# A change to a kernel

A Trainium2 kernel in Tile. Each change is traced through the code before it is run; then its result is given, and at the end why.

## The inputs

From the reference program:

~~~python
D_MODEL = 1024
BATCH = 1
SEQ = 256
DEPTH = 2
CHUNK = 64
CONV_CH = 512
CONV_K = 31
RET_HEADS = 4
RET_DK = 64
RET_DV = 128
RET_QK_W = RET_HEADS * RET_DK
RET_V_W = RET_HEADS * RET_DV
MIX_W = CONV_CH + RET_V_W
IN_W = 2 * CONV_CH + 2 * RET_QK_W + 2 * RET_V_W
ROPE_BASE = 10000.0
D_FF = 3584
N_EXPERTS = 8
TOP_K = 2
MOE_BLOCK = 256
N_DENSE = (DEPTH + 1) // 2
N_MOE = DEPTH // 2
ALPHA = (2.0 * DEPTH) ** 0.25
BETA = (8.0 * DEPTH) ** -0.25
LN_EPS = 1e-5
kernel_name = 'hybrid_conv_retention_moe_block'
_drawn_inputs = setup_inputs
def setup_inputs(seed: int = 0) -> dict:
    key = jax.random.key(seed)
    ks = jax.random.split(key, 20)
    def nrm(k, shape, scale):
        return jax.random.normal(k, shape, jnp.float32) * scale
    return {
        'x': nrm(ks[0], (BATCH, SEQ, D_MODEL), 1.0),
        'w_in': nrm(ks[1], (DEPTH, D_MODEL, IN_W), D_MODEL ** -0.5),
        'w_out': nrm(ks[2], (DEPTH, MIX_W, D_MODEL), BETA * MIX_W ** -0.5),
        'conv_w': nrm(ks[3], (DEPTH, CONV_K, CONV_CH), CONV_K ** -0.5),
        'conv_b': nrm(ks[4], (DEPTH, CONV_CH), 0.02),
        'conv_ln_g': 1.0 + nrm(ks[5], (DEPTH, CONV_CH), 0.02),
        'conv_ln_b': nrm(ks[6], (DEPTH, CONV_CH), 0.02),
        'ret_gn_g': 1.0 + nrm(ks[7], (DEPTH, RET_V_W), 0.02),
        'ln1_g': 1.0 + nrm(ks[8], (DEPTH, D_MODEL), 0.02),
        'ln1_b': nrm(ks[9], (DEPTH, D_MODEL), 0.02),
        'ln2_g': 1.0 + nrm(ks[10], (DEPTH, D_MODEL), 0.02),
        'ln2_b': nrm(ks[11], (DEPTH, D_MODEL), 0.02),
        'dense_w1': nrm(ks[12], (N_DENSE, D_MODEL, D_FF), D_MODEL ** -0.5),
        'dense_w3': nrm(ks[13], (N_DENSE, D_MODEL, D_FF), D_MODEL ** -0.5),
        'dense_w2': nrm(ks[14], (N_DENSE, D_FF, D_MODEL), BETA * D_FF ** -0.5),
        'moe_router': nrm(ks[15], (N_MOE, D_MODEL, N_EXPERTS), D_MODEL ** -0.5),
        'moe_w1': nrm(ks[16], (N_MOE, N_EXPERTS, D_MODEL, D_FF), D_MODEL ** -0.5),
        'moe_w3': nrm(ks[17], (N_MOE, N_EXPERTS, D_MODEL, D_FF), D_MODEL ** -0.5),
        'moe_w2': nrm(ks[18], (N_MOE, N_EXPERTS, D_FF, D_MODEL), BETA * D_FF ** -0.5),
    }
def setup_inputs(seed=0):
    import zlib
    import numpy as np
    out = dict(_drawn_inputs(seed))
    spreads = {}
    factors = {'conv_b': 3.884, 'conv_ln_g': 4.613, 'conv_ln_b': 5.503, 'ret_gn_g': 6.316}
    for name, (base, spread) in spreads.items():
        noise = np.random.default_rng([zlib.crc32(name.encode()), seed]).standard_normal(out[name].shape)
        drawn = base * np.exp(spread * noise) if base else spread * noise
        out[name] = __import__('jax').numpy.asarray(drawn.astype(out[name].dtype))
    for name, factor in factors.items():
        out[name] = (out[name] * factor).astype(out[name].dtype)
    return out
~~~

## The kernel

This version passes the check below. Lines that stand in the diff are not repeated here, as marked.

~~~python
import math
from contextlib import ExitStack
import numpy as np
import concourse.bass as bass
import concourse.tile as tile
from concourse import mybir
from concourse.bass import ds
from concourse._compat import with_exitstack
F32 = mybir.dt.float32
F32R = mybir.dt.float32r
BF = mybir.dt.bfloat16
I32 = mybir.dt.int32
AF = mybir.ActivationFunctionType
ALU = mybir.AluOpType
AX = mybir.AxisListType
D, S, DEPTH = 1024, 256, 2
CH, CK = 512, 31
H, DK, DV = 4, 64, 128
DFF, NE = 3584, 8
ALPHA = (2.0 * DEPTH) ** 0.25
EPS = 1e-5
KD = D // 128
NT = S // 128
PAD = CK - 1
NB = DFF // 512
MIXU = 14
# ... lines 27 to 82 stand in the diff
        ve = sm.tile(shape, F32, tag="ve", name="ve")
        v.tensor_scalar(ve, var, EPS, None, op0=ALU.add)
# ... lines 85 to 163 stand in the diff
                v.tensor_tensor(t2[:, :, s, :], pv[:, :, 1 - s, :],
                                rott[:, t, 1, 32 * s:32 * s + 32].unsqueeze(1).to_broadcast([128, 8, 32]), op=ALU.mult)
            o = qk[:, t, :].rearrange("p (g d) -> p g d", g=8)
# ... lines 167 to 196 stand in the diff
                    c0 = 256 if j else 128 * t
                    pe.matmul(p[:, h, :], PT[:, h, c0:c0 + 128], vt[:, j, 128 * h:128 * h + 128],
                              start=(j == 0), stop=(j == t), skip_group_check=True)
            st = sm.tile([128, H, 6], F32, tag="gst", name="gst")
            mv = sm.tile([128, H, 2], F32, tag="gmv", name="gmv")
            for h in range(H):
# ... lines 203 to 310 stand in the diff
    gp.iota(ie, pattern=[[0, NT], [1, NE]], base=-NE, channel_multiplier=0, allow_small_or_imprecise_dtypes=True)
    row = cst.tile([128, 128], F32, name="row")
    gp.iota(row, pattern=[[0, 128]], base=0, channel_multiplier=1, allow_small_or_imprecise_dtypes=True)
    tri = cst.tile([128, 128], BF, name="tri")
# ... lines 315 to 330 stand in the diff
        return a.unsqueeze(2).to_broadcast([128, NT, NE])
    def best(src, n):
        m = mo.tile([128, NT], F32, name=f"m{n}")
        v.tensor_reduce(m, src, axis=AX.X, op=ALU.max)
        q = mo.tile([128, NT, NE], F32, name=f"q{n}")
        v.tensor_tensor(q, src, bc(m), op=ALU.is_equal)
        v.tensor_tensor(q, q, ie, op=ALU.mult)
        i = mo.tile([128, NT], F32, name=f"i{n}")
        v.tensor_reduce(i, q, axis=AX.X, op=ALU.min)
        s = mo.tile([128, NT, NE], F32, name=f"s{n}")
        v.tensor_tensor(s, ie, bc(i), op=ALU.is_equal)
        return m, s
    m1, s1 = best(L, 1)
    L2 = mo.tile([128, NT, NE], F32, name="L2")
    v.scalar_tensor_tensor(L2, s1, -3.0e38, L, op0=ALU.mult, op1=ALU.add)
    m2, s2 = best(L2, 2)
    sel = mo.tile([128, NT, NE], F32, name="sel")
# ... lines 348 to 363 stand in the diff
    pe.matmul(pr[:, 1, :], ones, selb[:, 0, :], start=False, stop=True, skip_group_check=True)
    pe.matmul(pr[:, 2, :], ones, selb[:, 0, :], start=False, stop=False, skip_group_check=True)
    pe.matmul(pr[:, 2, :], ones, selb[:, 1, :], start=False, stop=True, skip_group_check=True)
    rk = mo.tile([128, NT, NE], F32, name="rk")
    v.scalar_tensor_tensor(rk, pr[:, 0:2, :], 1.0, sel, op0=ALU.add, op1=ALU.mult)
    v.tensor_scalar(rk, rk, -1.0, None, op0=ALU.add)
    cnt = mo.tile([128, 1], F32, name="cnt")
# ... lines 371 to 446 stand in the diff
        nonlocal ys
        if b == 0:
            ys = new_y()
        down(hT, [wm[e, 6 * b + 4], wm[e, 6 * b + 5]], ys, b == 0, b == NB - 1)
        if b == NB - 1:
            combine(ys, got[e][1], lambda t: gate[:, t, e:e + 1])
    for e in range(NE):
        for b in range(NB):
            if e % 2 == 1 and b == 3 and e + 1 < NE:
                fetch(e + 1)
            a = up([wm[e, 6 * b], wm[e, 6 * b + 1]], got[e][0])
            if todo:
                hT = turn(todo[2])
            cc = up([wm[e, 6 * b + 2], wm[e, 6 * b + 3]], got[e][0])
# ... lines 461 to 466 stand in the diff
        with tc.If(most > WIN):
            rk2 = mo.tile([128, NT, NE], F32, name="rk2")
            v.tensor_scalar(rk2, rk, -float(WIN), None, op0=ALU.add)
            with tc.For_i(0, NE, 1) as e:
                rc = mo.tile([128, NT, 2], F32, name="rc")
# ... lines 472 to 490 stand in the diff
    half = DK // 2
    inv = (10000.0 ** (-np.arange(half) / half)).astype(f)
    ang = (i.astype(f)[:, None] * inv[None, :]).astype(np.float64)
    cos, sin = np.cos(ang), np.sin(ang)
    rot = np.stack([np.concatenate([cos, cos], 1), np.concatenate([-sin, sin], 1)], 1)
    rot = rot.reshape(NT, 128, 2, DK).transpose(1, 0, 2, 3)
    mask = np.zeros((128, H, 384))
    for h in range(H):
        lg = math.log1p(-(2.0 ** (-5.0 - h)))
        m = np.exp(lg * np.abs(i[:, None] - i[None, :])) * (i[:, None] // 64 <= i[None, :] // 64) * DK ** -0.5
        mask[:, h, :256] = m[:128, :]
        mask[:, h, 256:] = m[128:, 128:]
    return rot.astype(f), mask.astype(f), np.eye(128, dtype=f)
def _rows(w, n):
    K, F = w.shape
    return w.reshape(K // 128 // n, n, 128, F).transpose(0, 2, 1, 3)
def _layout(inp):
    c = np.ascontiguousarray
    x = inp["x"].reshape(S, D)
    units = []
    for l in range(DEPTH):
        wi, wo = inp["w_in"][l], inp["w_out"][l]
        glu = wi[:, :2 * CH].reshape(KD, 128, 2, 4, 128).transpose(3, 1, 0, 2, 4)
        units += [glu.reshape(4, 128, 2048)]
        for g in range(3):
            units += [_rows(wi[:, 1024 + 512 * g:1536 + 512 * g], 4).reshape(2, 128, 2048)]
        units += [_rows(wo, 2).reshape(4, 128, 2048)]
    w1, w3, w2 = inp["dense_w1"][0], inp["dense_w3"][0], inp["dense_w2"][0]
    nf = DFF // 128
    a = np.stack([w1.reshape(KD, 128, nf, 128), w3.reshape(KD, 128, nf, 128)], 3)
    a = a.transpose(2, 1, 0, 3, 4).reshape(nf // 2, 2, 128, 2048)
    b = _rows(w2, 2).reshape(nf // 2, 1, 128, 2048)
    units += [np.concatenate([a, b], 1).reshape(nf // 2 * 3, 128, 2048)]
    ws = np.concatenate(units, 0)
    m1, m3, m2 = inp["moe_w1"][0], inp["moe_w3"][0], inp["moe_w2"][0]
    def cols(m):
        return m.reshape(NE, 2, 4, 128, NB, 512).transpose(0, 4, 1, 3, 2, 5).reshape(NE, NB, 2, 128, 2048)
    d = m2.reshape(NE, NB, 2, 2, 128, D).transpose(0, 1, 2, 4, 3, 5).reshape(NE, NB, 2, 128, 2048)
    wm = np.concatenate([cols(m1), cols(m3), d], 2).reshape(NE, FFU, 128, 2048)
    col = []
    for l in range(DEPTH):
        p = [inp["conv_w"][l].reshape(CK, 4, 128).transpose(2, 1, 0).reshape(128, 4 * CK)]
        for n in ("conv_b", "conv_ln_g", "conv_ln_b", "ret_gn_g"):
            p.append(inp[n][l].reshape(4, 128).T)
        col.append(np.concatenate(p, 1))
    col = np.stack(col, 1)
    lnp = np.stack([np.stack([inp[f"ln{i}_g"][l], inp[f"ln{i}_b"][l]]) for l in range(DEPTH) for i in (1, 2)])
    rot, mask, eye = _consts()
    return {
        "xT": c(x.T.reshape(KD, 128, S).transpose(1, 0, 2)),
        "x": c(x.reshape(NT, 128, D).transpose(1, 0, 2)),
        "ws": c(ws), "wm": c(wm), "cols": c(col), "lnp": c(lnp),
        "router": c(inp["moe_router"][0].reshape(KD, 128, NE).transpose(1, 0, 2)),
        "ident": eye, "rot": c(rot), "mask": c(mask),
    }
def kernel(**inputs):
    import concourse.bacc as _bacc
    import concourse.tile as _tile
    from concourse.bass_utils import run_bass_kernel_spmd as _run
    nc = _bacc.Bacc("TRN2", target_bir_lowering=False, num_devices=1)
    arrays, args = {}, []
    for name, a in _layout({k: np.asarray(a) for k, a in inputs.items()}).items():
        arrays[f"in_{name}_dram"] = a
        args.append(nc.dram_tensor(f"in_{name}_dram", a.shape, mybir.dt.from_np(a.dtype), kind="ExternalInput").ap())
    args.append(nc.dram_tensor("out_0_dram", (S, D), F32, kind="ExternalOutput").ap())
    with _tile.TileContext(nc) as tc:
        tile_hybrid(tc, *args)
    r = _run(nc, [arrays], core_ids=[0])
    return r.results[0]["out_0_dram"].reshape(1, S, D)
~~~

## The check

Each version is built for the chip and then run in the instruction-level simulator with its race detector on. The run must end, and the outputs must be finite and agree with the reference within bounds. A version can fail by a data race, a semaphore race, a deadlock, NaN or inf, wrong values, a read of memory that it has not written, or a refusal by the build. The simulator fills memory that was never written with NaN and refuses most reads of bytes that still belong to an earlier tile. Tile gives a tile its slot at its first write; tiles of one tag take their slots in the order in which the code first writes them, while other ready work may be reordered; a deadlock over slots is found when the kernel is built.

## Change 1, to the kernel above

~~~diff
--- before.py
+++ after.py
@@ -27,56 +27,73 @@
 FFU = 42
 WIN = 128
 GENERAL = True
+RAW1, RAW2, RAW3 = 6, 2, 2
+CONV_OFF = -400
+QK_NATIVE = True
+V_NATIVE = False
+POOL_GLU = 2
+LATE = 4
 C_CW, C_CB, C_CG, C_CBB, C_GN = 0, 124, 128, 132, 136
 NPC = 140
 @with_exitstack
 def tile_hybrid(ctx: ExitStack, tc, xT_in, x_in, ws, wm, cols, lnp, router, ident_in, rot, mask_in, out):
     nc = tc.nc
     v, sc, pe, gp = nc.vector, nc.scalar, nc.tensor, nc.gpsimd
+    A = slice(None)
     cst = ctx.enter_context(tc.tile_pool(name="cst", bufs=1))
+    raw = ctx.enter_context(tc.tile_pool(name="raw", bufs=RAW1))
+    spl = ctx.enter_context(tc.tile_pool(name="spl", bufs=4))
+    sm = ctx.enter_context(tc.tile_pool(name="sm", bufs=2))
     main = ctx.enter_context(tc.tile_pool(name="main", bufs=1))
-    raw = ctx.enter_context(tc.tile_pool(name="raw", bufs=5))
-    spl = ctx.enter_context(tc.tile_pool(name="spl", bufs=3))
-    sm = ctx.enter_context(tc.tile_pool(name="sm", bufs=2))
+    p1 = tc.alloc_tile_pool(name="p1", bufs=1, side="right")
+    pools = [raw] * RAW1
+    count = [0]
     def f32(ap):
         return ap.bitcast(F32)
-    def split(shape, src, pool, tag, bufs=None):
+    def tok(t):
+        return slice(128 * t, 128 * t + 128)
+    def half(h):
+        return slice(512 * h, 512 * h + 512)
+    def split(shape, src, pool, tag, bufs=None, eng=None):
         hi = pool.tile(shape, F32R, tag=tag + "h", name=tag + "h", bufs=bufs)
         lo = pool.tile(shape, F32R, tag=tag + "l", name=tag + "l", bufs=bufs)
         sc.copy(hi, src)
-        v.tensor_tensor(lo, src, f32(hi), op=ALU.subtract)
+        (eng or v).tensor_tensor(lo, src, f32(hi), op=ALU.subtract)
         return hi, lo
-    def unit(src):
-        r = raw.tile([128, 2048], F32, tag="raw", name="raw")
-        nc.sync.dma_start(r, src)
-        return split([128, 2048], r, spl, "w")
+    def load(src, parts=1):
+        pool = pools[count[0] % len(pools)]
+        count[0] += 1
+        r = pool.tile([128, 2048], F32, tag="raw", name="raw")
+        n = 2048 // parts
+        for i in range(parts):
+            nc.sync.dma_start(r[:, n * i:n * i + n], src[:, n * i:n * i + n])
+        return r
+    def halves(src, parts=1, eng=None):
+        r = load(src, parts)
+        return [split([128, 1024], r[:, 1024 * i:1024 * i + 1024], spl, "w", eng=eng) for i in range(2)]
     def mm3(o, a, b, first, last):
         pe.matmul(o, a[0], b[0], start=first, stop=False, skip_group_check=True)
         pe.matmul(o, a[0], b[1], start=False, stop=False, skip_group_check=True)
         pe.matmul(o, a[1], b[0], start=False, stop=last, skip_group_check=True)
     def two(p, *idx):
         return (p[0][idx], p[1][idx])
-    p1 = tc.alloc_tile_pool(name="p1", bufs=1, side="right")
-    xh = p1.tile([128, KD, S], F32R, tag="xh", name="xh")
-    xl = p1.tile([128, KD, S], F32R, tag="xl", name="xl")
-    for q in range(2):
-        r = raw.tile([128, 2048], F32, tag="raw", name="raw")
-        rv = r[:, :1024].rearrange("p (k t) -> p k t", k=4)
-        nc.sync.dma_start(rv, xT_in[:, 4 * q:4 * q + 4, :])
-        sc.copy(xh[:, 4 * q:4 * q + 4, :], rv)
-        v.tensor_tensor(xl[:, 4 * q:4 * q + 4, :], rv, f32(xh[:, 4 * q:4 * q + 4, :]), op=ALU.subtract)
-    colt = cst.tile([128, DEPTH, NPC], F32, name="colt")
-    nc.scalar.dma_start(colt, cols)
+    def view(p, pattern, **kw):
+        return [w.rearrange(pattern, **kw) for w in p]
+    xh = p1.tile([128, KD, S], F32R, name="xh")
+    xl = p1.tile([128, KD, S], F32R, name="xl")
+    xf = p1.tile([128, KD, S], F32, name="xf")
+    x = main.tile([128, NT, D], F32, name="x")
+    X = (xh, xl)
+    for q in range(4):
+        k = slice(2 * q, 2 * q + 2)
+        nc.sync.dma_start(xf[:, k, :], xT_in[:, k, :])
+        sc.copy(xh[:, k, :], xf[:, k, :])
+        v.tensor_tensor(xl[:, k, :], xf[:, k, :], f32(xh[:, k, :]), op=ALU.subtract)
+    colt = p1.tile([128, DEPTH, NPC], F32, name="colt")
     ident = cst.tile([128, 128], F32, name="ident")
-    nc.scalar.dma_start(ident, ident_in)
-    rott = cst.tile([128, NT, 2, DK], F32, name="rott")
-    nc.scalar.dma_start(rott, rot)
-    mask = cst.tile([128, H, 384], F32, name="mask")
-    nc.scalar.dma_start(mask, mask_in)
-    x = p1.tile([128, NT, D], F32, tag="x", name="x")
-    nc.scalar.dma_start(x, x_in)
+    rott = p1.tile([128, NT, 2, DK], F32, name="rott")
+    mask = p1.tile([128, H, 384], F32, name="mask")
     rt = cst.tile([128, KD, NE], F32, name="rt")
-    nc.scalar.dma_start(rt, router)
     neghalf = cst.tile([128, 8], F32, name="neghalf")
     v.memset(neghalf, -0.5)
     def rsqrt(shape, var):
@@ -85,79 +102,97 @@
         rs = sm.tile(shape, F32, tag="rs", name="rs")
         gp.tensor_tensor(rs, ve, neghalf[:, :shape[1]], op=ALU.pow)
         return rs
-    def ln_tile(t, parts, x_old, x_new, gt):
-        s = main.tile([128, D], F32, tag="s", name="s", bufs=2)
+    def norm(o, src, st, shape):
+        mv = sm.tile([128, 2], F32, tag="mv", name="mv")
+        v.bn_aggr(mv, st)
+        rs = rsqrt([128, 1], mv[:, 1:2])
+        nm = sm.tile([128, 1], F32, tag="nm", name="nm")
+        v.scalar_tensor_tensor(nm, mv[:, 0:1], -1.0, rs, op0=ALU.mult, op1=ALU.mult)
+        sc.activation(o, src, AF.Identity, scale=rs[:, 0:1], bias=nm[:, 0:1])
+    def ln_tile(t, parts, x, gt):
+        s = x[:, t, :] if parts is None else p1.tile([128, D], F32, tag="s", name="s", bufs=2)
         st = sm.tile([128, 2, 6], F32, tag="st", name="st")
         for h in range(2):
-            sl = slice(512 * h, 512 * h + 512)
             if parts is None:
-                src = x_old[:, t, sl]
+                src = x[:, t, half(h)]
             else:
-                v.scalar_tensor_tensor(s[:, sl], x_old[:, t, sl], ALPHA, parts[h], op0=ALU.mult, op1=ALU.add)
-                src = s[:, sl]
+                v.scalar_tensor_tensor(s[:, half(h)], x[:, t, half(h)], ALPHA, parts[h], op0=ALU.mult, op1=ALU.add)
+                src = s[:, half(h)]
             v.bn_stats(st[:, h, :], src)
         mv = sm.tile([128, 2], F32, tag="mv", name="mv")
         v.bn_aggr(mv, st)
         rs = rsqrt([128, 1], mv[:, 1:2])
         for h in range(2):
-            sl = slice(512 * h, 512 * h + 512)
-            src = x_old[:, t, sl] if parts is None else s[:, sl]
-            v.scalar_tensor_tensor(s[:, sl], src, mv[:, 0:1], gt[:, 0, sl], op0=ALU.subtract, op1=ALU.mult)
-            v.scalar_tensor_tensor(x_new[:, t, sl], s[:, sl], rs[:, 0:1], gt[:, 1, sl], op0=ALU.mult, op1=ALU.add)
+            src = s[:, half(h)]
+            v.scalar_tensor_tensor(s[:, half(h)], src, mv[:, 0:1], gt[:, 0, half(h)], op0=ALU.subtract, op1=ALU.mult)
+            v.scalar_tensor_tensor(x[:, t, half(h)], s[:, half(h)], rs[:, 0:1], gt[:, 1, half(h)],
+                                   op0=ALU.mult, op1=ALU.add)
     def load_lnp(i):
         gt = main.tile([128, 2, D], F32, tag="gt", name="gt")
-        nc.scalar.dma_start(gt, bass.AP(tensor=lnp.tensor, offset=lnp.offset + i * 2 * D, ap=[[0, 128], [D, 2], [1, D]]))
+        nc.sync.dma_start(gt, bass.AP(tensor=lnp.tensor, offset=lnp.offset + i * 2 * D, ap=[[0, 128], [D, 2], [1, D]]))
         return gt
-    def to_xT(psum, x_new, want_t=True):
-        xh = p1.tile([128, KD, S], F32R, tag="xh", name="xh")
-        xl = p1.tile([128, KD, S], F32R, tag="xl", name="xl")
-        for k in range(0, KD, 2):
-            p = psum.tile([128, 2, S], F32, tag="wk", name="wk")
-            for t in range(NT):
-                for j in range(2):
-                    pe.transpose(p[:, j, 128 * t:128 * t + 128], x_new[:, t, 128 * (k + j):128 * (k + j) + 128], ident)
-            sc.copy(xh[:, k:k + 2, :], p)
-            v.tensor_tensor(xl[:, k:k + 2, :], p, f32(xh[:, k:k + 2, :]), op=ALU.subtract)
-        return xh, xl
-    def mixer(l, X, x, psum, mp):
-        gt = load_lnp(2 * l)
+    def turn_x(t, psum, parts, full):
+        for k in range(0, KD, 4):
+            p = psum.tile([128, 4, 128], F32, tag="wk", name="wk")
+            for j in range(4):
+                pe.transpose(p[:, j, :], x[:, t, 128 * (k + j):128 * (k + j) + 128], ident)
+            if parts:
+                sc.copy(xh[:, k:k + 4, tok(t)], p)
+                v.tensor_tensor(xl[:, k:k + 4, tok(t)], p, f32(xh[:, k:k + 4, tok(t)]), op=ALU.subtract)
+            if full:
+                sc.copy(xf[:, k:k + 4, tok(t)], p)
+    def mixer(l, psum, mp):
         c = colt[:, l, :]
-        u = mp.tile([128, 4, PAD + S], F32, tag="u", name="u")
+        u = mp.tile([128, 4, PAD + S], F32, name="u")
         v.memset(u[:, :, :PAD], 0.0)
-        cv = mp.tile([128, 4, S], F32, tag="cv", name="cv")
-        mh = mp.tile([128, 8, S], F32R, tag="mh", name="mh")
-        ml = mp.tile([128, 8, S], F32R, tag="ml", name="ml")
+        cv = mp.tile([128, 4, S], F32, name="cv")
+        cvp = [psum.tile([128, 2, S], F32, tag="acc", name="acc") for _ in range(2)]
+        m = mp.tile([128, 8, S], F32, name="m")
         base = l * MIXU
+        qk = mp.tile([128, NT, 512], F32, name="qk")
+        qkT = mp.tile([128, 2, 2, S], F32, name="qkT")
+        vt = mp.tile([128, NT, 512], F32, name="vt")
+        sgt = mp.tile([128, NT, 512], F32, name="sgt")
+        PT = mp.tile([128, H, 384], F32, name="PT")
+        rz = mp.tile([128, NT, 512], F32, name="rz")
+        cn = mp.tile([128, NT, CH], F32, name="cn")
         def conv(cc):
             w = colt[:, l, C_CW + cc * CK:C_CW + cc * CK + CK]
-            o = cv[:, cc, :]
+            o = cvp[cc // 2][:, cc % 2, :]
             v.tensor_scalar(o, u[:, cc, 0:S], w[:, 0:1], c[:, C_CB + cc:C_CB + cc + 1], op0=ALU.mult, op1=ALU.add)
             for k in range(1, CK):
                 v.scalar_tensor_tensor(o, u[:, cc, k:k + S], w[:, k:k + 1], o, op0=ALU.mult, op1=ALU.add)
-        for cc in range(4):
-            W = unit(ws[base + cc])
-            W = [w.rearrange("p (k a f) -> p k a f", k=KD, a=2) for w in W]
+            sc.copy(cv[:, cc, :], o)
+        def glu(cc):
+            W = [view(w, "p (k a f) -> p k a f", k=4, a=2) for w in halves(ws[base + cc], 2 if l == 0 and cc == 0 else 1, gp if cc >= POOL_GLU else None)]
             p = psum.tile([128, 2, S], F32, tag="wk", name="wk")
-            for a in range(2):
-                for k in range(KD):
-                    mm3(p[:, a, :], two(W, slice(None), k, a), two(X, slice(None), k), k == 0, k == KD - 1)
+            for i in range(2):
+                for a in range(2):
+                    for k in range(4):
+                        mm3(p[:, a, :], two(W[i], A, k, a), two(X, A, 4 * i + k), i == 0 and a == 0 and k == 0,
+                            i == 1 and k == 3)
             sg = mp.tile([128, S], F32, tag="sgl", name="sgl", bufs=2)
             sc.activation(sg, p[:, 1, :], AF.Sigmoid)
             v.tensor_tensor(u[:, cc, PAD:], p[:, 0, :], sg, op=ALU.mult)
-            with tc.high_priority(offset=-400):
+            with tc.high_priority(offset=CONV_OFF):
                 conv(cc)
-        def proj(g):
-            ps = [psum.tile([128, 512], F32, tag="wk", name="wk") for _ in range(NT)]
-            for q in range(2):
-                W = unit(ws[base + 4 + 2 * g + q])
-                W = [w.rearrange("p (k f) -> p k f", k=4) for w in W]
-                for t in range(NT):
-                    for k in range(4):
-                        mm3(ps[t], two(X, slice(None), 4 * q + k, slice(128 * t, 128 * t + 128)),
-                            two(W, slice(None), k), q == 0 and k == 0, q == 1 and k == 3)
-            return ps
-        qk = mp.tile([128, NT, 512], F32, tag="qk", name="qk")
-        for t, p in enumerate(proj(0)):
+        class Proj:
+            def __init__(self, g, native):
+                self.native = native
+                if native:
+                    W = [load(ws[base + 4 + 2 * g + q]) for q in range(2)]
+                    self.W = [w.rearrange("p (k f) -> p k f", k=4) for w in W]
+                else:
+                    self.W = [view(w, "p (k f) -> p k f", k=2) for q in range(2) for w in halves(ws[base + 4 + 2 * g + q], 1, gp)]
+            def run(self, t):
+                p = psum.tile([128, 512], F32, tag="wk", name="wk")
+                for k in range(KD):
+                    if self.native:
+                        pe.matmul(p, xf[:, k, tok(t)], self.W[k // 4][:, k % 4, :], start=k == 0, stop=k == KD - 1)
+                    else:
+                        mm3(p, two(X, A, k, tok(t)), two(self.W[k // 2], A, k % 2), k == 0, k == KD - 1)
+                return p
+        def rotary(t, p):
             pv = p.rearrange("p (g s d) -> p g s d", g=8, s=2)
             t2 = mp.tile([128, 8, 2, 32], F32, tag="t2", name="t2")
             for s in range(2):
@@ -167,30 +202,20 @@
             v.tensor_tensor(o, p.rearrange("p (g d) -> p g d", g=8),
                             rott[:, t, 0, :].unsqueeze(1).to_broadcast([128, 8, 64]), op=ALU.mult)
             v.tensor_tensor(qk[:, t, :], qk[:, t, :], t2.rearrange("p g s d -> p (g s d)"), op=ALU.add)
-        qkT = mp.tile([128, 2, 2, S], F32, tag="qkT", name="qkT")
-        for i in range(2):
-            p = psum.tile([128, 2, S], F32, tag="wk", name="wk")
-            for t in range(NT):
+        def turn_qk(t):
+            p = psum.tile([128, 2, 2, 128], F32, tag="wk", name="wk")
+            for i in range(2):
                 for hp in range(2):
-                    pe.transpose(p[:, hp, 128 * t:128 * t + 128],
-                                 qk[:, t, 256 * i + 128 * hp:256 * i + 128 * hp + 128], ident)
-            sc.copy(qkT[:, i], p)
-        vt = mp.tile([128, NT, 512], F32, tag="vt", name="vt")
-        for t, p in enumerate(proj(1)):
-            sc.copy(vt[:, t, :], p)
-        PT = mp.tile([128, H, 384], F32, tag="PT", name="PT")
-        for h in range(H):
+                    pe.transpose(p[:, i, hp, :], qk[:, t, 256 * i + 128 * hp:256 * i + 128 * hp + 128], ident)
+            sc.copy(qkT[:, :, :, tok(t)], p)
+        def scores(h):
             r0, hp = 64 * (h % 2), h // 2
             p = psum.tile([128, 512], F32, tag="wk", name="wk")
             pe.matmul(p[:, 0:256], qkT[r0:r0 + 64, 1, hp, 0:128], qkT[r0:r0 + 64, 0, hp, :], start=True, stop=True)
             pe.matmul(p[:, 256:384], qkT[r0:r0 + 64, 1, hp, 128:256], qkT[r0:r0 + 64, 0, hp, 128:256],
                       start=True, stop=True)
             v.tensor_tensor(PT[:, h, :], p[:, :384], mask[:, h, :], op=ALU.mult)
-        sgt = mp.tile([128, NT, 512], F32, tag="sgt", name="sgt")
-        for t, p in enumerate(proj(2)):
-            sc.activation(sgt[:, t, :], p, AF.Silu)
-        rz = mp.tile([128, NT, 512], F32, tag="rz", name="rz")
-        for t in range(NT):
+        def retain(t):
             p = psum.tile([128, H, DV], F32, tag="wk", name="wk")
             for h in range(H):
                 for j in range(t + 1):
@@ -203,108 +228,146 @@
                 v.bn_stats(st[:, h, :], p[:, h, :])
                 v.bn_aggr(mv[:, h, :], st[:, h, :])
             rs = rsqrt([128, H], mv[:, :, 1])
+            nm = sm.tile([128, H], F32, tag="gnm", name="gnm")
+            v.scalar_tensor_tensor(nm, mv[:, :, 0], -1.0, rs, op0=ALU.mult, op1=ALU.mult)
             for h in range(H):
-                v.tensor_scalar(rz[:, t, 128 * h:128 * h + 128], p[:, h, :], mv[:, h, 0:1], rs[:, h:h + 1],
-                                op0=ALU.subtract, op1=ALU.mult)
+                sc.activation(rz[:, t, 128 * h:128 * h + 128], p[:, h, :], AF.Identity, scale=rs[:, h:h + 1],
+                              bias=nm[:, h:h + 1])
             v.tensor_tensor(rz[:, t, :], rz[:, t, :], sgt[:, t, :], op=ALU.mult)
-        for k in range(0, 4, 2):
+        def turn_r(k):
             p = psum.tile([128, 2, S], F32, tag="wk", name="wk")
-            for t in range(NT):
-                for j in range(2):
-                    pe.transpose(p[:, j, 128 * t:128 * t + 128], rz[:, t, 128 * (k + j):128 * (k + j) + 128], ident)
             for j in range(2):
-                gcol = c[:, C_GN + k + j:C_GN + k + j + 1]
-                sc.activation(mh[:, 4 + k + j, :], p[:, j, :], AF.Copy, scale=gcol)
-                v.scalar_tensor_tensor(ml[:, 4 + k + j, :], p[:, j, :], gcol, f32(mh[:, 4 + k + j, :]),
-                                       op0=ALU.mult, op1=ALU.subtract)
-        M = (mh, ml)
-        acc = [[psum.tile([128, 512], F32, tag="acc", name="acc") for _ in range(2)] for _ in range(NT)]
-        def wout(q, first, last):
-            W = unit(ws[base + 10 + q])
-            W = [w.rearrange("p (m f) -> p m f", m=2) for w in W]
-            for t in range(NT):
-                for m in range(2):
-                    for h in range(2):
-                        mm3(acc[t][h], two(M, slice(None), 2 * q + m, slice(128 * t, 128 * t + 128)),
-                            two(W, slice(None), m, slice(512 * h, 512 * h + 512)), first and m == 0, last and m == 1)
-        wout(2, True, False)
-        wout(3, False, False)
-        cn = mp.tile([128, NT, CH], F32, tag="cn", name="cn")
-        for t in range(NT):
+                for t in range(NT):
+                    pe.transpose(p[:, j, tok(t)], rz[:, t, 128 * (k + j):128 * (k + j) + 128], ident)
+            for j in range(2):
+                sc.activation(m[:, 4 + k + j, :], p[:, j, :], AF.Copy, scale=c[:, C_GN + k + j:C_GN + k + j + 1])
+        acc = [[None, None], [None, None]]
+        Wo = [None] * 4
+        def wout(t, h, qs, first):
+            if acc[t][h] is None:
+                acc[t][h] = psum.tile([128, 512], F32, tag="acc", name="acc")
+            for q in qs:
+                if Wo[q] is None:
+                    Wo[q] = load(ws[base + 10 + q]).rearrange("p (m f) -> p m f", m=2)
+                for i in range(2):
+                    pe.matmul(acc[t][h], m[:, 2 * q + i, tok(t)], Wo[q][:, i, half(h)],
+                              start=first and q == qs[0] and i == 0, stop=not first and q == qs[-1] and i == 1,
+                              skip_group_check=True)
+        def conv_ln(t):
             p = psum.tile([128, CH], F32, tag="wk", name="wk")
             for k in range(4):
-                pe.transpose(p[:, 128 * k:128 * k + 128], cv[:, k, 128 * t:128 * t + 128], ident)
+                pe.transpose(p[:, 128 * k:128 * k + 128], cv[:, k, tok(t)], ident)
             st = sm.tile([128, 6], F32, tag="cst", name="cstt")
             v.bn_stats(st, p)
-            mv = sm.tile([128, 2], F32, tag="cmv", name="cmv")
-            v.bn_aggr(mv, st)
-            rs = rsqrt([128, 1], mv[:, 1:2])
-            v.tensor_scalar(cn[:, t, :], p, mv[:, 0:1], rs[:, 0:1], op0=ALU.subtract, op1=ALU.mult)
-        for k in range(0, 4, 2):
-            p = psum.tile([128, 2, S], F32, tag="wk", name="wk")
-            for t in range(NT):
-                for j in range(2):
-                    pe.transpose(p[:, j, 128 * t:128 * t + 128], cn[:, t, 128 * (k + j):128 * (k + j) + 128], ident)
-            sl = mp.tile([128, 2, S], F32, tag="sl", name="sl", bufs=2)
-            for j in range(2):
-                sc.activation(sl[:, j, :], p[:, j, :], AF.Silu, bias=c[:, C_CBB + k + j:C_CBB + k + j + 1],
-                              scale=c[:, C_CG + k + j:C_CG + k + j + 1])
-            sc.copy(mh[:, k:k + 2, :], sl)
-            v.tensor_tensor(ml[:, k:k + 2, :], sl, f32(mh[:, k:k + 2, :]), op=ALU.subtract)
-        wout(0, False, False)
-        wout(1, False, True)
-        x2 = p1.tile([128, NT, D], F32, tag="x", name="x")
-        for t in range(NT):
-            ln_tile(t, acc[t], x, x2, gt)
-        return x2
-    def dense(X, x, psum, dp):
+            norm(cn[:, t, :], p, st, None)
+        def turn_c(t):
+            p = psum.tile([128, 4, 128], F32, tag="wk", name="wk")
+            for k in range(4):
+                pe.transpose(p[:, k, :], cn[:, t, 128 * k:128 * k + 128], ident)
+            for k in range(4):
+                sc.activation(m[:, k, tok(t)], p[:, k, :], AF.Silu, bias=c[:, C_CBB + k:C_CBB + k + 1],
+                              scale=c[:, C_CG + k:C_CG + k + 1])
+        if l > 0:
+            QK = Proj(0, True)
+            rotary(0, QK.run(0))
+        for cc in range(4):
+            if l == 0 and cc == 0:
+                nc.sync.dma_start(colt, cols)
+                nc.sync.dma_start(rott, rot)
+                nc.sync.dma_start(ident, ident_in)
+            glu(cc)
+        if l == 0:
+            nc.sync.dma_start(mask, mask_in)
+            QK = Proj(0, QK_NATIVE)
+            rotary(0, QK.run(0))
+        rotary(1, QK.run(1))
+        V = Proj(1, V_NATIVE)
+        for t in range(NT):
+            p = V.run(t)
+            sc.copy(vt[:, t, :], p)
+            turn_qk(t)
+        for h in range(H):
+            scores(h)
+        G = Proj(2, False)
+        for t in range(NT):
+            p = G.run(t)
+            sc.activation(sgt[:, t, :], p, AF.Silu)
+        if l == 0:
+            nc.sync.dma_start(x, x_in)
+            nc.sync.dma_start(rt, router)
+        gt = load_lnp(2 * l)
+        for t in range(NT):
+            retain(t)
+        for k in (0, 2):
+            turn_r(k)
+        for h in range(2):
+            wout(0, h, (2, 3), True)
+        for t in range(NT):
+            conv_ln(t)
+        for h in range(2):
+            wout(1, h, (2, 3), True)
+        for t in range(NT):
+            turn_c(t)
+        for t in range(NT):
+            for h in range(2):
+                wout(t, h, (0, 1), False)
+            ln_tile(t, acc[t], x, gt)
+            if l == 0:
+                turn_x(t, psum, True, False)
+    def dense(psum, dp):
         gt = load_lnp(1)
         base = DEPTH * MIXU
+        nf = DFF // 128
         acc = [[psum.tile([128, 512], F32, tag="acc", name="acc") for _ in range(2)] for _ in range(NT)]
-        nf = DFF // 128
-        W2 = {}
-        def down(f, hp):
-            if f % 2 == 0:
-                W = unit(ws[base + f // 2 * 3 + 2])
-                W2[0] = [w.rearrange("p (m f) -> p m f", m=2) for w in W]
-            for t in range(NT):
-                for h in range(2):
-                    mm3(acc[t][h], two(hp, slice(None), slice(128 * t, 128 * t + 128)),
-                        two(W2[0], slice(None), f % 2, slice(512 * h, 512 * h + 512)), f == 0, f == nf - 1)
-        prev = None
+        W2, hs = {}, {}
+        def down(f, t, hs_=(0, 1)):
+            if f not in W2:
+                W = halves(ws[base + f // 2 * 3 + 2])
+                W2[f], W2[f + 1] = W
+            for h in hs_:
+                mm3(acc[t][h], two(hs[f], A, tok(t)), two(W2[f], A, half(h)), f == 0, f == nf - 1)
         for f in range(nf):
-            W = unit(ws[base + f // 2 * 3 + f % 2])
-            W = [w.rearrange("p (k a f) -> p k a f", k=KD, a=2) for w in W]
+            W = [view(w, "p (k a f) -> p k a f", k=4, a=2) for w in halves(ws[base + f // 2 * 3 + f % 2])]
             p = psum.tile([128, 2, S], F32, tag="wk", name="wk")
-            for a in range(2):
-                for k in range(KD):
-                    mm3(p[:, a, :], two(W, slice(None), k, a), two(X, slice(None), k), k == 0, k == KD - 1)
-            if prev is not None:
-                down(f - 1, prev)
+            for i in range(2):
+                for a in range(2):
+                    for k in range(4):
+                        mm3(p[:, a, :], two(W[i], A, k, a), two(X, A, 4 * i + k), i == 0 and a == 0 and k == 0,
+                            i == 1 and k == 3)
+            if 0 < f < nf - LATE + 1:
+                for t in range(NT):
+                    down(f - 1, t)
             sg = dp.tile([128, S], F32, tag="sg", name="sg", bufs=2)
             sc.activation(sg, p[:, 0, :], AF.Silu)
             hh = dp.tile([128, S], F32, tag="hh", name="hh", bufs=2)
             v.tensor_tensor(hh, p[:, 1, :], sg, op=ALU.mult)
-            prev = split([128, S], hh, dp, "hs", 2)
-        down(nf - 1, prev)
-        x2 = p1.tile([128, NT, D], F32, tag="x", name="x")
-        for t in range(NT):
-            ln_tile(t, acc[t], x, x2, gt)
-        return x2
+            hs[f] = split([128, S], hh, dp, "hs", LATE + 1)
+        for t in range(NT):
+            if t < NT - 1:
+                for f in range(nf - LATE, nf):
+                    down(f, t)
+            else:
+                for h in range(2):
+                    for f in range(nf - LATE, nf):
+                        down(f, t, (h,))
+            ln_tile(t, acc[t], x, gt)
+            turn_x(t, psum, True, True)
     with tc.tile_pool(name="ps1", bufs=4, space=bass.MemoryType.PSUM) as psum:
-        with tc.tile_pool(name="mp0", bufs=1, side="right") as mp:
-            x = mixer(0, (xh, xl), x, psum, mp)
-            X = to_xT(psum, x)
-        with tc.tile_pool(name="dp", bufs=1, side="right") as dp:
-            x = dense(X, x, psum, dp)
-            X = to_xT(psum, x)
-        with tc.tile_pool(name="mp1", bufs=1, side="right") as mp:
-            x = mixer(1, X, x, psum, mp)
-            X = to_xT(psum, x)
-    mo = ctx.enter_context(tc.tile_pool(name="mo", bufs=1))
-    pac = ctx.enter_context(tc.tile_pool(name="pac", bufs=4, space=bass.MemoryType.PSUM))
-    py = ctx.enter_context(tc.tile_pool(name="py", bufs=2, space=bass.MemoryType.PSUM))
-    ptp = ctx.enter_context(tc.tile_pool(name="ptp", bufs=2, space=bass.MemoryType.PSUM))
+        with tc.tile_pool(name="mp0", bufs=1, side="right", reuse_waits="tile") as mp:
+            mixer(0, psum, mp)
+        with tc.tile_pool(name="dp", bufs=1, side="right", reuse_waits="tile") as dp:
+            dense(psum, dp)
+        with tc.tile_pool(name="mp1", bufs=1, side="right", reuse_waits="tile") as mp:
+            mixer(1, psum, mp)
+        for t in range(NT):
+            turn_x(t, psum, False, True)
+    mo = ctx.enter_context(tc.tile_pool(name="mo", bufs=1, reuse_waits="tile"))
+    raw2 = ctx.enter_context(tc.tile_pool(name="raw2", bufs=RAW2, reuse_waits="tile"))
+    pools[:] = [raw] * RAW1 + [raw2] * RAW2
+    count[0] %= RAW1
+    pac = ctx.enter_context(tc.tile_pool(name="pac", bufs=4, space=bass.MemoryType.PSUM, reuse_waits="tile"))
+    py = ctx.enter_context(tc.tile_pool(name="py", bufs=2, space=bass.MemoryType.PSUM, reuse_waits="tile"))
+    ptp = ctx.enter_context(tc.tile_pool(name="ptp", bufs=2, space=bass.MemoryType.PSUM, reuse_waits="tile"))
     iota = cst.tile([128, 128], F32, name="iota")
     gp.iota(iota, pattern=[[1, 128]], base=0, channel_multiplier=0, allow_small_or_imprecise_dtypes=True)
     ie = cst.tile([128, NT, NE], F32, name="ie")
@@ -315,16 +378,10 @@
     v.tensor_tensor(tri, row, iota, op=ALU.is_lt)
     ones = cst.tile([128, 128], BF, name="ones")
     v.memset(ones, 1.0)
-    gt = load_lnp(3)
-    xn = split([128, NT, D], x, mo, "xn")
-    acc = mo.tile([128, NT, D], F32, name="accx")
-    v.tensor_scalar(acc, x, ALPHA, None, op0=ALU.mult)
-    rts = split([128, KD, NE], rt, mo, "rts")
     pl = ptp.tile([128, NT, NE], F32, tag="tp", name="pl")
     for t in range(NT):
         for k in range(KD):
-            mm3(pl[:, t, :], two(X, slice(None), k, slice(128 * t, 128 * t + 128)), two(rts, slice(None), k),
-                t == 0 and k == 0, t == NT - 1 and k == KD - 1)
+            pe.matmul(pl[:, t, :], xf[:, k, tok(t)], rt[:, k, :], start=k == 0, stop=k == KD - 1, skip_group_check=True)
     L = mo.tile([128, NT, NE], F32, name="L")
     v.tensor_copy(L, pl)
     def bc(a):
@@ -348,16 +405,6 @@
     v.tensor_tensor(sel, s1, s2, op=ALU.add)
     selb = mo.tile([128, NT, NE], BF, name="selb")
     v.tensor_copy(selb, sel)
-    g = mo.tile([128, 4, NT], F32, name="g")
-    v.tensor_tensor(g[:, 0], m2, m1, op=ALU.subtract)
-    sc.activation(g[:, 1], g[:, 0], AF.Exp)
-    v.tensor_scalar(g[:, 0], g[:, 1], 1.0, None, op0=ALU.add)
-    v.reciprocal(g[:, 2], g[:, 0])
-    v.tensor_tensor(g[:, 3], g[:, 1], g[:, 2], op=ALU.mult)
-    gate = mo.tile([128, NT, NE], F32, name="gate")
-    v.tensor_tensor(gate, s1, bc(g[:, 2]), op=ALU.mult)
-    v.tensor_tensor(s2, s2, bc(g[:, 3]), op=ALU.mult)
-    v.tensor_tensor(gate, gate, s2, op=ALU.add)
     pr = ptp.tile([128, NT + 1, NE], F32, tag="tp", name="pr")
     pe.matmul(pr[:, 0, :], tri, selb[:, 0, :], start=True, stop=True, skip_group_check=True)
     pe.matmul(pr[:, 1, :], tri, selb[:, 1, :], start=False, stop=False, skip_group_check=True)
@@ -371,76 +418,93 @@
     v.tensor_reduce(cnt, pr[:, 2, :], axis=AX.X, op=ALU.max)
     cnti = mo.tile([128, 1], I32, name="cnti")
     v.tensor_copy(cnti, cnt)
-    p1.release()
-    mo = ctx.enter_context(tc.tile_pool(name="mo2", bufs=1))
+    xn = [mo.tile([128, NT, D], F32R, name="xnh"), mo.tile([128, NT, D], F32R, name="xnl")]
+    for t in range(NT):
+        sc.copy(xn[0][:, t, :], x[:, t, :])
+        v.tensor_tensor(xn[1][:, t, :], x[:, t, :], f32(xn[0][:, t, :]), op=ALU.subtract)
     def gather(rk_of, n):
-        P = mo.tile([128, NT, n * 128], F32R, tag="P", name="P", bufs=2)
-        for i in range(n):
-            for t in range(NT):
+        P = mo.tile([128, NT, n * 128], F32R, tag="P", name="P")
+        for t in range(NT):
+            for i in range(n):
                 v.tensor_scalar(P[:, t, 128 * i:128 * i + 128], iota, rk_of(i, t), None, op0=ALU.is_equal)
-        gh = mo.tile([128, KD, n * 128], F32R, tag="gh", name="gh", bufs=2)
-        gl = mo.tile([128, KD, n * 128], F32R, tag="gl", name="gl", bufs=2)
+        gs = [[mo.tile([128, KD, 128], F32R, tag=tag, name=tag, bufs=3) for tag in ("gh", "gl")] for i in range(n)]
         for k in range(0, KD, 2):
-            p = ptp.tile([128, 2, n * 128], F32, tag="tp", name="pg")
+            p = ptp.tile([128, 2, n, 128], F32, tag="tp", name="pg")
             for j in range(2):
                 for t in range(NT):
                     for i in range(2):
-                        pe.matmul(p[:, j, :], xn[i][:, t, 128 * (k + j):128 * (k + j) + 128], P[:, t, :],
+                        pe.matmul(p[:, j, :, :], xn[i][:, t, 128 * (k + j):128 * (k + j) + 128], P[:, t, :],
                                   start=(j == 0 and t == 0 and i == 0), stop=(t == NT - 1 and i == 1),
                                   skip_group_check=True)
-            sc.copy(gh[:, k:k + 2, :], p)
-            v.tensor_tensor(gl[:, k:k + 2, :], p, f32(gh[:, k:k + 2, :]), op=ALU.subtract)
+            for i in range(n):
+                sc.copy(gs[i][0][:, k:k + 2, :], p[:, :, i, :])
+                v.tensor_tensor(gs[i][1][:, k:k + 2, :], p[:, :, i, :], f32(gs[i][0][:, k:k + 2, :]), op=ALU.subtract)
         PT = mo.tile([128, n, S], F32R, tag="PTx", name="PTx", bufs=2)
         p = ptp.tile([128, n, S], F32, tag="tp", name="pt")
         for i in range(n):
             for t in range(NT):
-                pe.transpose(p[:, i, 128 * t:128 * t + 128], f32(P[:, t, 128 * i:128 * i + 128]), ident)
+                pe.transpose(p[:, i, tok(t)], f32(P[:, t, 128 * i:128 * i + 128]), ident)
         sc.copy(PT, p)
-        return (gh, gl), PT
+        return gs, PT
     def combine(y, PT, gate_of):
-        ys = [split([128, 512], y[h], mo, f"y{h}", 1) for h in range(2)]
         for h in range(2):
+            ys = split([128, 512], y[h], mo2, "ys", 2)
             for t in range(NT):
                 p = ptp.tile([128, 512], F32, tag="tp", name="pc")
                 for i in range(2):
-                    pe.matmul(p, PT[:, 128 * t:128 * t + 128], ys[h][i], start=(i == 0), stop=(i == 1))
-                o = acc[:, t, 512 * h:512 * h + 512]
+                    pe.matmul(p, PT[:, tok(t)], ys[i], start=(i == 0), stop=(i == 1))
+                o = acc[:, t, half(h)]
                 v.scalar_tensor_tensor(o, p, gate_of(t), o, op0=ALU.mult, op1=ALU.add)
     def up(srcs, G):
         p = pac.tile([128, 512], F32, tag="ac", name="ac")
         for q in range(2):
-            W = unit(srcs[q])
-            W = [w.rearrange("p (k f) -> p k f", k=4) for w in W]
+            W = [view(w, "p (k f) -> p k f", k=2) for w in halves(srcs[q])]
             for k in range(4):
-                mm3(p, two(G, slice(None), 4 * q + k), two(W, slice(None), k), q == 0 and k == 0, q == 1 and k == 3)
+                mm3(p, two(G, A, 4 * q + k), two(W[k // 2], A, k % 2), q == 0 and k == 0, q == 1 and k == 3)
         return p
     def act(a, cc):
-        sg = mo.tile([128, 512], F32, tag="sg", name="sg", bufs=1)
+        sg = mo2.tile([128, 512], F32, tag="sg", name="sg", bufs=1)
         sc.activation(sg, a, AF.Silu)
-        hh = mo.tile([128, 512], F32, tag="hh", name="hh", bufs=2)
+        hh = mo2.tile([128, 512], F32, tag="hh", name="hh", bufs=2)
         v.tensor_tensor(hh, cc, sg, op=ALU.mult)
         return hh
     def turn(hh):
         p = ptp.tile([128, 4, 128], F32, tag="tp", name="ph")
         for j in range(4):
             pe.transpose(p[:, j, :], hh[:, 128 * j:128 * j + 128], ident)
-        return split([128, 4, 128], p, mo, "ht", 2)
+        return split([128, 4, 128], p, mo2, "ht", 2)
     def down(hT, srcs, y, first, last):
         for q in range(2):
-            W = unit(srcs[q])
-            W = [w.rearrange("p (m f) -> p m f", m=2) for w in W]
+            W = halves(srcs[q])
             for m in range(2):
                 for h in range(2):
-                    mm3(y[h], two(hT, slice(None), 2 * q + m), two(W, slice(None), m, slice(512 * h, 512 * h + 512)),
+                    mm3(y[h], two(hT, A, 2 * q + m), two(W[m], A, half(h)),
                         first and q == 0 and m == 0, last and q == 1 and m == 1)
     def new_y():
         return [py.tile([128, 512], F32, tag="y", name="y") for _ in range(2)]
     got = {}
     def fetch(e0):
-        G, PT = gather(lambda i, t: rk[:, t, e0 + i:e0 + i + 1], 2)
+        gs, PT = gather(lambda i, t: rk[:, t, e0 + i:e0 + i + 1], 2)
         for i in range(2):
-            got[e0 + i] = ([a[:, :, 128 * i:128 * i + 128] for a in G], PT[:, i, :])
+            got[e0 + i] = (gs[i], PT[:, i, :])
     fetch(0)
+    g = mo.tile([128, 4, NT], F32, name="g")
+    v.tensor_tensor(g[:, 0], m2, m1, op=ALU.subtract)
+    sc.activation(g[:, 1], g[:, 0], AF.Exp)
+    v.tensor_scalar(g[:, 0], g[:, 1], 1.0, None, op0=ALU.add)
+    v.reciprocal(g[:, 2], g[:, 0])
+    v.tensor_tensor(g[:, 3], g[:, 1], g[:, 2], op=ALU.mult)
+    gate = mo.tile([128, NT, NE], F32, name="gate")
+    v.tensor_tensor(gate, s1, bc(g[:, 2]), op=ALU.mult)
+    v.tensor_tensor(s2, s2, bc(g[:, 3]), op=ALU.mult)
+    v.tensor_tensor(gate, gate, s2, op=ALU.add)
+    acc = x
+    v.tensor_scalar(acc, x, ALPHA, None, op0=ALU.mult)
+    p1.release()
+    raw3 = ctx.enter_context(tc.tile_pool(name="raw3", bufs=RAW3, reuse_waits="tile"))
+    mo2 = ctx.enter_context(tc.tile_pool(name="mo2", bufs=1, reuse_waits="tile"))
+    pools[:] = [raw] * RAW1 + [raw2] * RAW2 + [raw3] * RAW3
+    count[0] %= RAW1 + RAW2
     todo = None
     ys = None
     def finish(e, b, hT):
@@ -461,6 +525,7 @@
             if todo:
                 finish(todo[0], todo[1], hT)
             todo = (e, b, act(a, cc))
+    gt = load_lnp(3)
     finish(todo[0], todo[1], turn(todo[2]))
     if GENERAL:
         most = nc.values_load(cnti[0:1, 0:1], min_val=0, max_val=S)
@@ -472,19 +537,19 @@
                 for t in range(NT):
                     v.tensor_copy(rc[:, t, 0:1], rk2[:, t, ds(e, 1)])
                     v.tensor_copy(rc[:, t, 1:2], gate[:, t, ds(e, 1)])
-                G, PT = gather(lambda i, t: rc[:, t, 0:1], 1)
+                gs, PT = gather(lambda i, t: rc[:, t, 0:1], 1)
                 yy = new_y()
                 for b in range(NB):
                     def src(i):
                         return wm[ds(e, 1), 6 * b + i].rearrange("o p f -> (o p) f")
-                    a = up([src(0), src(1)], G)
-                    cc = up([src(2), src(3)], G)
+                    a = up([src(0), src(1)], gs[0])
+                    cc = up([src(2), src(3)], gs[0])
                     hT = turn(act(a, cc))
                     down(hT, [src(4), src(5)], yy, b == 0, b == NB - 1)
                 combine(yy, PT[:, 0, :], lambda t: rc[:, t, 1:2])
     for t in range(NT):
-        ln_tile(t, None, acc, acc, gt)
-        nc.sync.dma_start(out[128 * t:128 * t + 128, :], acc[:, t, :])
+        ln_tile(t, None, acc, gt)
+        nc.sync.dma_start(out[tok(t), :], acc[:, t, :])
 def _consts():
     f = np.float32
     i = np.arange(S)
~~~

### Trace

1. Hunks in order.
 - Constants; pools: raw 6 × 8192 B, spl 4 × two 4096 B halves, p1 moved up; `load`, `halves`, `split(eng=)`; xh, xl, xf, x allocated once.
 - colt, rott, mask move to p1; their DMAs move to the sync queue inside `mixer`.
 - `norm`, in-place `ln_tile`, `turn_x`.
 - Mixer: conv accumulates in PSUM tag "acc" (`cvp`); `glu`, `Proj`, `rotary`, `turn_qk`, `retain`, `wout`, `conv_ln`, `turn_c`.
 - Dense: per-t `down`, LATE = 4, hs with 5 buffers.
 - MoE: pools mo, raw2, raw3, mo2; native fp32 router; per-expert gh/gl with 3 buffers; `acc = x`; gate and `p1.release()` after `fetch(0)`; `load_lnp(3)` later.

2. SBUF space, mixer. raw 49152, spl 32768, main (x, gt) 16384, p1 (xh, xl, xf 24576; colt 1120; rott 1024; mask 6144; s 8192) 41056. mp: u 4576, cv 4096, m 8192, qk, qkT, vt, sgt 16384, PT 6144, rz and cn 8192, sgl 2048, t2 2048 = 51680. Sum 191040, plus about 3 KB for cst and sm. Usable is about 208 KiB, 212992 B, as the Trainium skill's SBUF page gives it. It fits.

3. SBUF space, `fetch(0)` while p1 is live. 98304 (raw, spl, main) + 41056 + mo (xn 16384, P 2048, gh/gl 24576, PTx 4096, small tiles about 900) 48004 + raw2 16384 = 203748; cst 2400 and sm about 770 give about 206920 B. About 6 KB remain. After release, p1's 41056 gives way to raw3 16384 and mo2 (ys 8192, sg 2048, hh 4096, ht 8192) 22528 = 38912, which is smaller.

4. Are the moved constants written before being read? On l = 0, `nc.sync.dma_start(colt, cols)`, rott and ident precede `glu(0)`, whose `conv` is the first reader of colt. `c = colt[:, l, :]` only makes a view. Mask is loaded before `scores`, x before `ln_tile`, rt before the router. ident is first used by `turn_qk`. All of them have their writer first, so the tracked dependency exists.

5. PSUM in the mixer: wk 4 + acc 4 = 8 banks. Tag "acc" first writes run cvp0 (conv 0), cvp1 (conv 2), acc00, acc01, acc10, acc11. The fifth needs cvp0 back; its last reader is `sc.copy(cv[:, cc, :], o)` of cc = 1, which depends on nothing of acc. `wout(1, ...)` stands after `conv_ln`, which needs cv anyway. Conv's lower priority delays acc00 but no cycle arises.

6. Is conv in PSUM legal? `v.scalar_tensor_tensor(o, u[...], w, o, ...)` has one PSUM tensor input and an fp32 output, and u and w are in SBUF. The skill's PSUM page allows VectorE one PSUM tensor input. The first write is `v.tensor_scalar`, so nothing is unwritten. Two cc share a bank, so the ScalarE copy of cc = 0 may meet VectorE writes of cc = 1; both belong to one tile, and Tile serializes same-bank accesses of two engines within it.

7. `glu` accumulation: start only at i = 0, a = 0, k = 0. That clears the bank's bits over all four quadrants; a = 1, i = 0, k = 0 then finds clear bits and overwrites; i = 1 adds to both halves. There is no second clear while either group is open. Dense uses the same form. In the router, t = 1 starts after t = 0 is complete, and clearing bits leaves data in place.

8. Weight layouts. A glu unit is (k=8, a=2, f=128); its first 1024 columns are k 0..3, matched by `4 * i + k`. A proj unit holds 4 rows of 512; halves hold 2, `self.W[k // 2]`, `k % 2`, k = 7 gives W[3], row 1. Native form: `self.W[k // 4][:, k % 4, :]`. w2 units are m=2 by 1024, so each half is one f. MoE up and down match likewise.

9. spl slots (4). V holds all four; both `V.run` calls precede G's splits. Dense, middle trip f = 3: up3 takes 2, then W2[2], W2[3]; at f = 4 W2[3] plus up4's two make 3. Last: `0 < f < 25` drains down to 23, then 24..27 need W2[24..27], all four slots, with up27 finished. hs: 24..27 live is 4 of 5. raw slots: l = 1 holds QK's two through four glus, exactly 6 loads. Wo holds 4 of 6.

10. Do xh, xl, xf go stale? Mixer 0 refreshes xh and xl only, which dense reads; dense refreshes all three, mixer 1 reads xf for q/k and xh/xl elsewhere; afterwards `turn_x(t, psum, False, True)` refreshes xf, which the router reads. Mixer 0's `turn_x` overwrites xh after all projections, a tracked write-after-read.

11. In place x: `ln_tile` reads x into s, then writes x. The final call with `parts` None has `s = x[:, t, :]`, so no p1 tile after release. The subtraction runs in place element on element. xn is split from x before `v.tensor_scalar(acc, x, ALPHA, ...)`.

12. GpSimd operands: `eng=gp` subtracts raw and spl tiles, all SBUF. PSUM splits (`turn`, `combine`) use the default VectorE. `norm` and `retain` use Identity with [128,1] scale and bias: x·rs − mean·rs, the same value.

13. gh/gl with 3 slots: `fetch(2)` at e = 1, b = 3 needs two; expert 0's last `up` was at e = 0, b = 6, so its slot and the third are free. P has one slot and is read only inside `gather`; the next gather waits for its last reader. `combine` reads gate, set after `fetch(0)` and before the loop.

14. New operand form: `p[:, j, :, :]` is [128, n, 128] against a moving `P[:, t, :]` of [128, 256]. Counts agree and the output is contiguous, 1 KiB inside a 2 KiB bank. Whether the builder compares shapes or counts is not shown; the Trainium skill does not say. The `reuse_waits` argument is likewise only a name here.

15. gt on one slot: `load_lnp(1)` waits for mixer 0's last `ln_tile`; every weight that needs is loaded earlier in code. `load_lnp(3)` waits only on mixer 1.

16. Precision: wout and q/k become fp32 matmuls without a split, as the scores already were; the router drops its three-term split for fp32. No accuracy is lost there.

17. Weighing: no printed line leads to a race, cycle, stale read or wrong value. The riskiest access is conv accumulating in shared PSUM banks, closed by same-bank ordering within one tile and by the copy into cv before reuse. The residual risk is a build refusal from the matmul shape form or tight space. The forecast is a pass.

Verdict before the run: it passes the check (chance of passing: 80 in 100).

### Result

The version passed the check.

## Why change 1 passed

A near version read memory that it had not written, or went out of bounds:

~~~text
RuntimeError: Attempt to read data for sbuf tensor colt_89 (id: 10) accessed memory that's uninitialized
~~~

From that version to this one:

~~~diff
--- before.py
+++ after.py
@@ -272,9 +272,9 @@
             rotary(0, QK.run(0))
         for cc in range(4):
-            glu(cc)
             if l == 0 and cc == 0:
                 nc.sync.dma_start(colt, cols)
                 nc.sync.dma_start(rott, rot)
                 nc.sync.dma_start(ident, ident_in)
+            glu(cc)
         if l == 0:
             nc.sync.dma_start(mask, mask_in)
~~~

The easiest break is the moved constant load. The old code filled colt by `nc.scalar.dma_start(colt, cols)` before any mixer ran; the change deletes that and only allocates `colt = p1.tile([128, DEPTH, NPC], F32, name="colt")`. The first real reader is `conv(cc)`, which `glu(cc)` calls: its `v.tensor_scalar` takes `w[:, 0:1]` and the `c[:, C_CB + cc:...]` column.

In the passing version `nc.sync.dma_start(colt, cols)` stands before `glu(cc)` in the trip l = 0, cc = 0. The near version differs only in placing `glu(cc)` above the three loads, and its message names `colt_89` as uninitialized. The pair is likely that `tensor_scalar` read of the first conv against no earlier write; the message does not name the reading instruction.

The deciding rule comes from the code and the stated check: a read needs a writer earlier in code order, because dependencies are recorded as instructions are traced. The low priority of `with tc.high_priority(offset=CONV_OFF)` only delays conv in scheduling and cannot supply a missing earlier writer. rott and ident moved too, but their first readers, `rotary` and `turn_qk`, come after all four `glu` calls in either order.

The trace in hindsight. The forecast was right. Step 4 decided it: it named `conv` inside `glu(0)` as the first reader of colt and found the load ahead of it, exactly the order the near version reverses. The last step instead ranked conv's PSUM sharing as the riskiest access; that stayed clean in this run.

Recounted: 191040 B for the mixer, 203748 B at `fetch(0)`, 38912 B against p1's 41056 B.

Step 14 left open whether the builder accepts the `p[:, j, :, :]` shape and the `reuse_waits` name; the pass settles both for the build. The tight space sum of step 3 is also settled for the build. Chip behaviour was not run.

To carry over. When a change moves a constant's load from set-up into a loop or helper, find the first real reader, through nested calls such as `glu` into `conv`, and check that the load stands before that call in code order; a lower scheduling priority does not help.
